# A change to a kernel

A Trainium2 kernel in Tile. Each change is traced through the code before it is run; then its result is given, and at the end why.

## The inputs

From the reference program:

~~~python
D_MODEL = 1024
BATCH = 1
SEQ = 2048
DEPTH = 1
CTX_LEN = 256
GRID_W = 64
EXPAND = 2
D_MIX = EXPAND * D_MODEL
D_S5 = D_MIX // 2
D_LRU = D_MIX - D_S5
S5_GROUP = 16
S5_GROUPS = D_S5 // S5_GROUP
S5_STATE = 64
LRU_HEADS = 16
LRU_HEAD_DIM = D_LRU // LRU_HEADS
LRU_C = 8.0
CONV_W = 4
CONV_PAD = (1, 2)
N_DIR = 2
EPS = 1e-6
kernel_name = "hybrid_s5_rglru_prefix_block"
~~~

The reference program's inputs, by name, type and shape:

~~~text
x: float32 [1, 2048, 1024]
c: float32 [1, 1024]
ctx: float32 [1, 256, 1024]
c_ctx: float32 [1024]
w_mod: float32 [1, 1024, 3072]
b_mod: float32 [1, 3072]
norm_g: float32 [1, 1024]
w_in: float32 [1, 1024, 4096]
s5_a_re: float32 [1, 2, 64, 64]
s5_a_im: float32 [1, 2, 64, 64]
s5_log_step: float32 [1, 2, 64]
s5_b_re: float32 [1, 2, 64, 64, 16]
s5_b_im: float32 [1, 2, 64, 64, 16]
s5_c_re: float32 [1, 2, 64, 16, 64]
s5_c_im: float32 [1, 2, 64, 16, 64]
s5_d: float32 [1, 1024]
s5_w_glu: float32 [1, 1024, 1024]
s5_b_glu: float32 [1, 1024]
lru_conv_w: float32 [1, 4, 1024]
lru_conv_b: float32 [1, 1024]
lru_w_a: float32 [1, 2, 16, 64, 64]
lru_b_a: float32 [1, 2, 1024]
lru_w_x: float32 [1, 2, 16, 64, 64]
lru_b_x: float32 [1, 2, 1024]
lru_lam: float32 [1, 2, 1024]
w_out: float32 [1, 2048, 1024]
final_g: float32 [1024]
~~~

## The kernel

This version passes the check below. Parts that the changes do not touch are left out, as marked.

~~~python
import math
from contextlib import ExitStack
from itertools import chain, islice
import concourse.bass as bass
import concourse.tile as tile
from concourse import mybir
from concourse.masks import make_identity
F32 = mybir.dt.float32
F32R = mybir.dt.float32r
AF = mybir.ActivationFunctionType
ALU = mybir.AluOpType
PSUM = bass.MemoryType.PSUM
DRAM = bass.MemoryType.DRAM
P = 128
D = 1024
KT = 8
L = 2048
LC = 256
ROWS = 32
EPS = 1e-6
G = 64
NCH = 144
T = 16
TWO_PI = 2.0 * math.pi
def merge(main, *sides):
    acc = [0.0] * len(sides)
    for _ in main:
        for i, (gen, rate) in enumerate(sides):
            acc[i] += rate
            while acc[i] >= 1.0:
                acc[i] -= 1.0
                next(gen, None)
RT = {}
def drain(gen):
    if gen is not None:
        for _ in gen:
            pass
class Block:
    def __init__(self, tc, ios):
        self.tc, self.nc = tc, tc.nc
        self.io = ios
    def constants(self, cp):
        nc, io = self.nc, self.io
        self.ident = cp.tile([P, P], F32, name="ident")
        make_identity(nc, self.ident)
        self.eps = cp.tile([P, 1], F32, name="eps")
        nc.vector.memset(self.eps, EPS)
        self.col = {}
    def columns(self, cp, tmp, rows, eng, silu=False):
        nc = self.nc
        n = sum(k for _, k in rows)
        st = tmp.tile([P, P], F32, tag="vst", bufs=2, name="vst")
# ... lines 53 to 58 left out
        ps = self.psT.tile([P, 512], F32, tag="t", name="psv")
        nc.tensor.transpose(ps[:, :n], st[:n, :], self.ident[:n, :n])
        ct = cp.tile([P, n], F32, name=f"vcol{n}")
        nc.vector.tensor_copy(out=ct, in_=ps[:, :n])
        off = 0
        for name, k in rows:
            self.col[name] = ct[:, off:off + k]
            off += k
    def vectors(self, cp, tmp):
        self.columns(cp, tmp, [("norm_g", 8), ("b_mod", 24), ("lru_conv_w", 32), ("lru_conv_b", 8), ("lru_b_a", 16),
                               ("lru_b_x", 16), ("lru_lam", 16), ("s5_b_glu", 8)], self.nc.gpsimd)
    def flat(self, name):
        ap = self.io[name]
        nd = len(ap.shape)
        if nd == 1:
            return ap
        names = " ".join("abcdef"[:nd])
        return ap.rearrange(f"{names} -> ({names})")
    def lam_consts(self, cp, tmp):
        nc, v = self.nc, self.nc.vector
        lam = self.col["lru_lam"]
        t = lambda n: tmp.tile([P, 16], F32, name=n)
        ab, z, s, s2, acc, mx = (t(n) for n in ("lab", "lz", "ls", "ls2", "lacc", "lmx"))
# ... lines 82 to 95 left out
        self.c8h = cp.tile([P, 16], F32, name="c8h")
        self.nc8 = cp.tile([P, 16], F32, name="nc8")
        v.tensor_scalar(out=self.c8h, in0=acc, scalar1=4.0, scalar2=None, op0=ALU.mult)
        v.tensor_scalar(out=self.nc8, in0=acc, scalar1=-8.0, scalar2=None, op0=ALU.mult)
    def adaln(self, cp, tmp):
        nc, v = self.nc, self.nc.vector
        wm = self.io["w_mod"].rearrange("o (k p) n -> p (o k) n", p=P)
        sc = self.cond = cp.tile([P, KT, 2], F32, name="cond")
        v.tensor_copy(out=sc[:, :, 0], in_=self.col["c"])
        v.tensor_copy(out=sc[:, :, 1], in_=self.col["c_ctx"])
        ps2 = self.psG.tile([P, 512], F32, tag="g", name="psm2")
        pm = ps2[:, :32].rearrange("p (j s) -> p j s", s=2)
        prev = None
        for ch in range(9):
            row = None
            if ch < 8:
                w = tmp.tile([P, KT, 256], F32, tag="wmod", bufs=3, name="wmod")
                nc.sync.dma_start(out=w, in_=wm[:, :, ch * 256:(ch + 1) * 256])
                ps = self.psM.tile([P, 512], F32, tag="mm", name="psm")
                for k in range(KT):
                    nc.tensor.matmul(ps[0:2, :256], lhsT=sc[:, k, :], rhs=w[:, k, :], start=(k == 0), stop=(k == KT - 1))
                row = tmp.tile([2, 256], F32, tag="modrow", bufs=2, name="modrow")
# ... lines 118 to 123 left out
        self.ga = cp.tile([P, 2, KT], F32, name="ga")
        self.sh = cp.tile([P, 2, KT], F32, name="sh")
        bm = self.col["b_mod"]
        for s in range(2):
            v.tensor_add(out=self.sh[:, s, :], in0=pm[:, 0:8, s], in1=bm[:, 0:8])
            v.tensor_add(out=self.ga[:, s, :], in0=pm[:, 8:16, s], in1=bm[:, 8:16])
            v.scalar_tensor_tensor(out=self.ga[:, s, :], in0=self.ga[:, s, :], scalar=1.0,
                                   in1=self.col["norm_g"], op0=ALU.add, op1=ALU.mult)
    def gate_row(self, pool, tmp):
        nc, v = self.nc, self.nc.vector
        wm = self.io["w_mod"].rearrange("o (k p) n -> p (o k) n", p=P)
        self.gt = pool.tile([P, D], F32, name="gt")
        ones = tmp.tile([1, P], F32, name="ones")
        row = tmp.tile([1, D], F32, name="gtrow")
        v.memset(ones, 1.0)
        nc.sync.dma_start(out=row, in_=self.io["b_mod"][0:1, 2 * D:3 * D])
        for n in range(8):
            w = self.wp.tile([P, KT, P], F32, tag="wraw", bufs=2, name="wgt")
            nc.sync.dma_start(out=w, in_=wm[:, :, 2 * D + n * P:2 * D + (n + 1) * P])
            ps = self.psT.tile([P, 512], F32, tag="t", name="psg")
            for k in range(KT):
                nc.tensor.matmul(ps[0:1, :P], lhsT=self.cond[:, k, 0:1], rhs=w[:, k, :],
                                 start=(k == 0), stop=(k == KT - 1))
            yield
            sl = slice(n * P, (n + 1) * P)
            v.tensor_add(out=row[:, sl], in0=ps[0:1, :P], in1=row[:, sl])
        for n in range(2):
            sl = slice(n * 512, (n + 1) * 512)
            ps = self.psT.tile([P, 512], F32, tag="t", name="psg2")
            nc.tensor.matmul(ps, lhsT=ones, rhs=row[:, sl], start=True, stop=True)
            nc.scalar.copy(out=self.gt[:, sl], in_=ps)
            yield
    def xhat(self, tmp, new, srcs, s, act):
        nc, v = self.nc, self.nc.vector
        n = len(srcs)
        xs = []
        rs = tmp.tile([P, 4], F32, tag="rs", bufs=3, name="rs")
        for i, src in enumerate(srcs):
            x = tmp.tile([P, D], F32, tag="xrow", bufs=6 if not act else 4, name="xrow")
            src(x)
            sq = tmp.tile([P, D], mybir.dt.bfloat16, tag="xf", bufs=2, name="sq")
            nc.scalar.activation(out=sq, in_=x, func=AF.Square, accum_out=rs[:, i:i + 1])
            xs.append(x)
        nc.scalar.activation(out=rs[:, :n], in_=rs[:, :n], func=AF.Sqrt, scale=1.0 / D, bias=self.eps)
        v.reciprocal(out=rs[:, :n], in_=rs[:, :n])
        for i, x in enumerate(xs):
            if act:
                nc.scalar.activation(out=x, in_=x, func=AF.Copy, scale=rs[:, i:i + 1])
            else:
                v.tensor_scalar(out=x, in0=x, scalar1=rs[:, i:i + 1], scalar2=None, op0=ALU.mult)
        yield
        w = n * P
        hi, lo = new()
        for k in range(KT):
            ps = self.psT.tile([P, 512], F32, tag="t", name="pst")
            for i in range(n):
                nc.tensor.transpose(ps[:, i * P:(i + 1) * P], xs[i][:, k * P:(k + 1) * P], self.ident)
            xf = tmp.tile([P, 512], F32, tag="xf", bufs=2, name="xf")
            nc.scalar.activation(out=xf[:, :w], in_=ps[:, :w], func=AF.Identity, bias=self.sh[:, s, k:k + 1],
                                 scale=self.ga[:, s, k:k + 1])
            if act:
                nc.scalar.copy(out=hi[:, k, :w], in_=xf[:, :w])
            else:
                v.tensor_copy(out=hi[:, k, :w], in_=xf[:, :w])
            v.tensor_sub(out=lo[:, k, :w], in0=xf[:, :w], in1=hi[:, k, :w])
            if k % 4 == 3:
                yield
    def xrows(self, q, i):
        def load(t):
            xv = self.io["x"].rearrange("o (r c) d -> c (o r) d", c=64)
            self.nc.sync.dma_start(out=t, in_=xv[16 * q + 4 * i:16 * q + 4 * i + 4])
        return load
    def ctxrows(self, i):
        def load(t):
            self.nc.sync.dma_start(out=t, in_=self.io["ctx"][0, i * P:(i + 1) * P, :])
        return load
    def wblock(self, pool, src, copy):
        nc = self.nc
        lo = pool.tile([P, KT, P], F32R, tag="wlo", bufs=2, name="wlo")
        hi = pool.tile([P, KT, P], F32R, tag="whi", bufs=2, name="whi")
        raw = pool.tile([P, KT, P], F32, tag="wraw", bufs=2, name="wraw")
        nc.sync.dma_start(out=raw, in_=src)
        copy(out=hi, in_=raw)
        nc.vector.tensor_sub(out=lo, in0=raw, in1=hi)
        return hi, lo
    def mm3(self, ps, whi, wlo, xhi, xlo, kt=KT):
        nc = self.nc
        for k in range(kt):
            nc.tensor.matmul(ps, lhsT=whi(k), rhs=xhi(k), start=(k == 0), stop=False)
            nc.tensor.matmul(ps, lhsT=whi(k), rhs=xlo(k), start=False, stop=False)
            nc.tensor.matmul(ps, lhsT=wlo(k), rhs=xhi(k), start=False, stop=(k == kt - 1))
    def projections(self, half, kinds):
        nc = self.nc
        win = self.io["w_in"].rearrange("o (k p) n -> p (o k) n", p=P)
        base = {"u_s5": 0, "g_s5": D, "u_lru": 2 * D, "g_lru": 3 * D}
        def weights(kind, b):
            cs = base[kind] + b * P
            return self.wblock(self.wp, win[:, :, cs:cs + P], nc.vector.tensor_copy if half else nc.scalar.copy)
        blocks = [(kind, b) for group in kinds for b in range(8) for kind in group]
        w = weights(*blocks[0])
        for i, (kind, b) in enumerate(blocks):
            whi, wlo = w
            tiles = [2 * half, 2 * half + 1]
            if half == 0 and kind[0] == "u":
                tiles = ["c"] + tiles
            r = slice(b * P, (b + 1) * P)
            if kind == "u_s5":
                off = 16 if half == 0 else 0
                st = self.stp.tile([P, T, 64 + off], F32, tag="st4", bufs=2, name="zst")
            elif kind == "g_s5":
                st = self.stp.tile([P, T, 64], F32, tag="st4", bufs=2, name="gst")
            for tl in tiles:
                n = 256 if tl == "c" else 512
                xh, xl = self.xh[tl]
                ps = self.psM.tile([P, 512], F32, tag="mm", name="pp")
                self.mm3(ps[:, :n], lambda k: whi[:, k, :], lambda k: wlo[:, k, :],
                         lambda k: xh[:, k, :n], lambda k: xl[:, k, :n])
                if kind in ("u_lru", "g_lru"):
                    o = self.stp.tile([P, 512], F32, tag="st2", bufs=3, name="ust")
                    if kind == "u_lru":
                        nc.scalar.copy(out=o[:, :n], in_=ps[:, :n])
                        pos = 0 if tl == "c" else LC + tl * 512
                        nc.scalar.dma_start(out=self.U[r, pos:pos + n], in_=o[:, :n])
                    else:
                        nc.scalar.activation(out=o, in_=ps, func=AF.Silu)
                        nc.scalar.dma_start(out=self.GL[r, tl * 512:tl * 512 + 512], in_=o)
                elif kind == "u_s5":
                    if tl == "c":
                        nc.scalar.copy(out=st[:, ::-1, 0:16], in_=ps[:, :256].rearrange("p (c j) -> p j c", j=T))
                    else:
                        o = off + (tl % 2) * 32
                        nc.scalar.copy(out=st[:, ::-1, o:o + 32], in_=ps.rearrange("p (j r) -> p j r", j=T))
                else:
                    o = (tl % 2) * 32
                    nc.scalar.activation(out=st[:, :, o:o + 32], in_=ps.rearrange("p (j r) -> p j r", j=T),
                                         func=AF.Silu)
                if tl == tiles[0] and i + 1 < len(blocks):
                    w = weights(*blocks[i + 1])
                yield
            if kind == "u_s5":
                cs = slice(80, NCH) if half else slice(0, 80)
                for kt in range(2):
                    nc.sync.dma_start(out=self.ZU[kt, r, :, cs], in_=st[:, kt * 8:kt * 8 + 8, :])
            elif kind == "g_s5":
                nc.scalar.dma_start(out=self.GS[half][r], in_=st)
    def lru_weights(self, lp, b):
        nc = self.nc
        gw = lp.tile([P, 2, 2, P], F32, tag="gw", bufs=2, name="gw")
        nc.gpsimd.memset(gw[0:64, :, :, 64:128], 0.0)
        nc.gpsimd.memset(gw[64:128, :, :, 0:64], 0.0)
        for w, name in enumerate(("lru_w_a", "lru_w_x")):
            for e in range(2):
                src = self.io[name][0, :, 2 * b + e].rearrange("d i j -> i d j")
                nc.sync.dma_start(out=gw[e * 64:(e + 1) * 64, :, w, e * 64:(e + 1) * 64], in_=src)
        return gw
    def lru(self, lp):
        nc, v = self.nc, self.nc.vector
        X0 = LC + 3
        N = X0 + L
        tl_x = [(X0 + i * 512, 512) for i in range(4)]
        cw, cb = self.col["lru_conv_w"], self.col["lru_conv_b"]
        c_, x_ = slice(0, LC), slice(X0, N)
        rows = lambda b: slice(b * P, (b + 1) * P)
        def load(b):
            gw = self.lru_weights(lp, b)
            ut = lp.tile([P, N + 3], F32, tag="ut", bufs=1, name="ut")
            nc.gpsimd.memset(ut[:, 0:1], 0.0)
            nc.gpsimd.memset(ut[:, LC + 1:LC + 4], 0.0)
            nc.gpsimd.memset(ut[:, N + 1:N + 3], 0.0)
            nc.sync.dma_start(out=ut[:, 1:1 + LC], in_=self.U[rows(b), 0:LC])
            nc.sync.dma_start(out=ut[:, X0 + 1:X0 + 1 + L], in_=self.U[rows(b), LC:])
            return gw, ut
        def conv(b, ut):
            xc = lp.tile([P, N], F32, tag="xc", bufs=1, name="xc")
            nc.scalar.activation(out=xc, in_=ut[:, 1:1 + N], func=AF.Identity, bias=cb[:, b:b + 1],
                                 scale=cw[:, 8 + b:9 + b])
            for k in (0, 2, 3):
                v.scalar_tensor_tensor(out=xc, in0=ut[:, k:k + N], scalar=cw[:, k * 8 + b:k * 8 + b + 1],
                                       in1=xc, op0=ALU.mult, op1=ALU.add)
            return xc
        def gates(b, d, gw, xc):
            rr = lp.tile([P, N], F32, tag="rr", bufs=2, name="rr")
            gi = lp.tile([P, N], F32, tag="gi", bufs=3, name="gi")
            bias = [self.col[n][:, d * 8 + b:d * 8 + b + 1] for n in ("lru_b_a", "lru_b_x")]
            for o, n in [(0, X0)] + (tl_x if d == 0 else tl_x[::-1]):
                for w, dst in ((0, rr), (1, gi)):
                    ps = self.psG.tile([P, 512], F32, tag="g", name="pg")
                    nc.tensor.matmul(ps[:, :n], lhsT=gw[:, d, w, :], rhs=xc[:, o:o + n], start=True, stop=True)
                    nc.scalar.activation(out=dst[:, o:o + n], in_=ps[:, :n], func=AF.Sigmoid, bias=bias[w])
                yield rr, gi
        def decay(b, d, rr):
            aa = lp.tile([P, N], F32, tag="aa", bufs=2, name="aa")
            dc = slice(d * 8 + b, d * 8 + b + 1)
            nc.scalar.activation(out=aa, in_=rr, func=AF.Exp, scale=self.nc8[:, dc])
            nc.scalar.activation(out=rr, in_=rr, func=AF.Tanh, scale=self.c8h[:, dc])
            return aa
        def root(rr):
            nc.scalar.activation(out=rr, in_=rr, func=AF.Sqrt)
        def inject(rr, gi, aa):
            v.scalar_tensor_tensor(out=rr, in0=aa, scalar=1.0, in1=rr, op0=ALU.add, op1=ALU.mult)
            v.tensor_mul(out=gi, in0=gi, in1=rr)
        def scan(d, gi, aa):
            f = (lambda t, s: t[:, s]) if d == 0 else (lambda t, s: t[:, s][:, ::-1])
            init = gi[:, LC - 1:LC] if d == 0 else gi[:, 0:1]
            v.tensor_tensor_scan(out=f(gi, c_), data0=f(aa, c_), data1=f(gi, c_), initial=0.0,
                                 op0=ALU.mult, op1=ALU.add)
            v.tensor_tensor_scan(out=f(gi, x_), data0=f(aa, x_), data1=f(gi, x_), initial=init,
                                 op0=ALU.mult, op1=ALU.add)
        gw, ut = load(0)
        xc = conv(0, ut)
        yield from range(10)
        for b in range(8):
            if b < 7:
                gw2, ut = load(b + 1)
            for rf, gf in gates(b, 0, gw, xc):
                yield
            af = decay(b, 0, rf)
            v.tensor_mul(out=gf, in0=gf, in1=xc)
            yield from range(5)
            root(rf)
            yield from range(3)
            for i, (rb, gb) in enumerate(gates(b, 1, gw, xc)):
                yield
                if i == 1:
                    inject(rf, gf, af)
                if i == 4:
                    scan(0, gf, af)
            ab = decay(b, 1, rb)
            v.tensor_mul(out=gb, in0=gb, in1=xc)
            yield from range(5)
            if b < 7:
                gw, xc = gw2, conv(b + 1, ut)
            root(rb)
            yield from range(7)
            inject(rb, gb, ab)
            scan(1, gb, ab)
            v.tensor_add(out=gb[:, x_], in0=gb[:, x_], in1=gf[:, x_])
            yo = lp.tile([P, T, 4, ROWS], F32, tag="rr", bufs=2, name="yo")
            for q in range(4):
                g = lp.tile([P, 512], F32, tag="gl", bufs=2, name="gl")
                nc.sync.dma_start(out=g, in_=self.GL[rows(b), q * 512:(q + 1) * 512])
                v.tensor_mul(out=yo[:, :, q, :],
                             in0=gb[:, X0 + q * 512:X0 + (q + 1) * 512].rearrange("p (j r) -> p j r", j=T),
                             in1=g.rearrange("p (j r) -> p j r", j=T))
            nc.gpsimd.dma_start(out=self.YL[rows(b), :], in_=yo.rearrange("p j q r -> p (j q r)"))
            yield
    def s5_params(self, sp, tmp):
        nc, v = self.nc, self.nc.vector
        S, B3 = [P, G], [P, G, T]
        tt = lambda n: tmp.tile(S, F32, tag="prm_" + n, bufs=1, name="prm_" + n)
        raw = {}
        for nm in ("s5_a_re", "s5_a_im"):
            st = tmp.tile([G, 2, 64], F32, tag="prm_st", bufs=2, name="prm_st")
            nc.sync.dma_start(out=st, in_=self.io[nm][0].rearrange("d g n -> g d n"))
            ps = self.psT.tile([P, 512], F32, tag="t", name="psp")
# ... lines 379 to 392 left out
        MAGIC = 12582912.0
# ... lines 394 to 407 left out
        self.PR = sp.tile([P, G, T], F32, name="PR")
        self.PI = sp.tile([P, G, T], F32, name="PI")
        QR = tmp.tile([P, T + 1, G], F32, name="QR")
        QI = tmp.tile([P, T + 1, G], F32, name="QI")
# ... lines 412 to 415 left out
        ta = tmp.tile([P, 8, G], F32, name="ta")
# ... lines 417 to 431 left out
        self.A16 = self.cp.tile([P, 2, 2, G], F32, name="A16")
# ... lines 433 to 437 left out
        cR, cI, a1R, a1I = (sp.tile(S, F32, name=n) for n in ("cR", "cI", "a1R", "a1I"))
# ... lines 439 to 456 left out
        self.CE = sp.tile([P, 3] + B3[1:], F32, name="CE")
        self.WE = sp.tile([P, G, 3, T], F32, name="WE")
        bR, bI = self.WE[:, :, 0], self.WE[:, :, 1]
        for nm, t in (("s5_b_re", bR), ("s5_b_im", bI)):
            for d in range(2):
                nc.sync.dma_start(out=t[d * 64:(d + 1) * 64], in_=self.io[nm][0, d].rearrange("g n h -> n g h"))
        for nm, q, sign in (("s5_c_re", 0, 1.0), ("s5_c_im", 1, -1.0)):
            tv = self.CE[:, q].rearrange("p (a b) h -> p a (b h)", b=8)
            for half in range(2):
                st = self.stp.tile([P, 512], F32, tag="st2", bufs=3, name="cst").rearrange(
                    "p (a d n) -> p a d n", a=4, d=2)
                for d in range(2):
                    src = self.io[nm][0, d, half * 32:(half + 1) * 32].rearrange("(a b) h n -> (b h) a n", b=8)
                    nc.sync.dma_start(out=st[:, :, d, :], in_=src)
                ps = self.psG.tile([P, 512], F32, tag="g", name="psc")
                for a in range(4):
# ... lines 473 to 476 left out
        self.BR, self.BI = sp.tile(B3, F32, name="BR"), sp.tile(B3, F32, name="BI")
        def cmul(oR, oI, sR, sI, xR, xI, t):
            sR, sI = (s.unsqueeze(2).to_broadcast(B3) for s in (sR, sI))
            v.tensor_mul(out=oR, in0=xR, in1=sR)
            v.tensor_mul(out=t, in0=xI, in1=sI)
            v.tensor_sub(out=oR, in0=oR, in1=t)
            v.tensor_mul(out=oI, in0=xI, in1=sR)
            v.tensor_mul(out=t, in0=xR, in1=sI)
            v.tensor_add(out=oI, in0=oI, in1=t)
# ... lines 486 to 490 left out
    def s5_tables(self, tp):
        nc, v = self.nc, self.nc.vector
        bb = [tp.tile([P, 2, 2, 2, T], F32, name=f"bblk{i}") for i in range(3)]
        for t in bb:
            v.memset(t, 0.0)
        def product(o, sh, pR, pI, x, xsw):
            t = tp.tile(sh, F32, tag="ot", bufs=1, name="ot")
            v.tensor_mul(out=o, in0=pR, in1=x)
            v.tensor_mul(out=t, in0=pI, in1=xsw)
            v.tensor_add(out=o, in0=o, in1=t)
        def outputs(gq):
            E = tp.tile([P, 2, 4, T, T], F32, tag="E", bufs=2, name="E")
            gs = slice(4 * gq, 4 * gq + 4)
            sh = [P, 4, T, T]
            pR, pI = (p[:, gs, :].unsqueeze(3).to_broadcast(sh) for p in (self.PR, self.PI))
            for c in range(2):
                x, xsw = (self.CE[:, i, gs, :].unsqueeze(2).to_broadcast(sh) for i in (c, c + 1))
                product(E[:, c], sh, pR, pI, x, xsw)
            nc.gpsimd.dma_start(out=self.ED[gq], in_=E.rearrange("p c g i h -> p (c g i h)"))
            return E
        def inputs(gp, W, kt):
            gs = slice(2 * gp, 2 * gp + 2)
            sh = [P, 2, 2 * T, 8]
            pR, pI = (p[:, gs, kt * 8:kt * 8 + 8].unsqueeze(2).to_broadcast(sh) for p in (self.PR, self.PI))
            x, xsw = (self.WE[:, gs, i:i + 2, :].rearrange("p g c h -> p g (c h)").unsqueeze(3).to_broadcast(sh)
                      for i in (1, 0))
            product(W[:, kt].rearrange("p g c h j -> p g (c h) j"), sh, pR, pI, x, xsw)
        def transposed(gp, W):
            Wt = tp.tile([P, 2, 2, 2, P], F32, tag="Wt", bufs=2, name="Wt")
            for g in range(2):
                ps = self.psT.tile([P, 512], F32, tag="t", name="psw")
# ... lines 522 to 530 left out
        def masked(gp):
            gs = slice(2 * gp, 2 * gp + 2)
            blk = bb[gp % 3]
            for c, src in ((0, self.BR), (1, self.BI)):
                for d in range(2):
                    nc.scalar.copy(out=blk[d * 64:(d + 1) * 64, c, :, d, :], in_=src[d * 64:(d + 1) * 64, gs, :])
            return blk
        def lags(E, blk):
            ps = self.psG.tile([P, 512], F32, tag="g", name="psk")
            pk = ps[:, :128].rearrange("p (a g d h) -> p a g d h", a=2, g=2, d=2)
            for a in range(2):
                for g in range(2):
                    for c in range(2):
                        nc.tensor.matmul(pk[:, a, g], lhsT=E[:, c, g, a * 8:a * 8 + 8, :].rearrange("p i h -> p (i h)"),
                                         rhs=blk[:, c, g], start=(c == 0), stop=(c == 1))
            return pk
        def keep(gp, pk, kt_sb):
            q = (gp % 2) * 2
            for a in range(2):
                v.tensor_copy(out=kt_sb[:, a, :, q:q + 2, :], in_=pk[:, a].rearrange("p g d h -> p d g h"))
        def rows(kt_sb):
            ps = self.psG.tile([P, 512], F32, tag="g", name="psk2")
            for a in range(2):
                nc.tensor.transpose(ps[:, a * P:(a + 1) * P], kt_sb[:, a].rearrange("p d g h -> p (d g h)"), self.ident)
            z = ps[0:64, 256:272]
            lag0 = lambda a, d: kt_sb[:, a, d].rearrange("p g h -> p (g h)")
            nc.tensor.matmul(z, lhsT=lag0(0, 0), rhs=self.ident[:, 0:16], start=True, stop=False)
            nc.tensor.matmul(z, lhsT=lag0(1, 1), rhs=self.ident[:, 112:128], start=False, stop=True)
            kk = self.stp.tile([P, 512], F32, tag="st2", bufs=3, name="kk")[:, :256]
            nc.scalar.copy(out=kk, in_=ps[:, :256])
            return z, kk
        def store(g0, z, kk):
            k0 = tp.tile([64, T], F32, tag="k0", bufs=2, name="k0")
            v.scalar_tensor_tensor(out=k0, in0=self.dmask, scalar=self.d64[:, g0 // 4:g0 // 4 + 1], in1=z,
                                   op0=ALU.mult, op1=ALU.add)
            kd = self.KD[g0:g0 + 4]
            nc.gpsimd.dma_start(out=kd[:, :, 0:15, :].rearrange("g h l k -> (g h) (l k)"), in_=kk[64:128, 0:240])
            nc.gpsimd.dma_start(out=kd[:, :, 16:31, :].rearrange("g h l k -> (g h) (l k)"), in_=kk[0:64, 16:256])
            nc.gpsimd.dma_start(out=kd[:, :, 15, :].rearrange("g h k -> (g h) k"), in_=k0)
        kt_sb = last = quad = None
        made = {}
        for gp in range(G // 2 + 3):
# ... lines 573 to 583 left out
            if gp < G // 2:
# ... lines 585 to 587 left out
                E = E4[:, :, gp % 2 * 2:gp % 2 * 2 + 2]
            yield
            if pg >= 0 and pg < G // 2:
                if pg % 2 == 0:
                    kt_sb = tp.tile([P, 2, 2, 4, T], F32, tag="kts", bufs=2, name="kts")
# ... lines 593 to 595 left out
            if gp < G // 2:
                W = tp.tile([P, 2, 2, 2, T, 8], F32, tag="W", bufs=3, name="W")
# ... lines 598 to 603 left out
    def s5_skip(self, cp, tmp):
        nc, v = self.nc, self.nc.vector
        st = tmp.tile([16, 64], F32, name="dst")
        nc.sync.dma_start(out=st, in_=self.flat("s5_d").rearrange("(a b) -> a b", b=64))
        ps = self.psT.tile([P, 512], F32, tag="t", name="psd")
        nc.tensor.transpose(ps[:64, :16], st, self.ident[:16, :16])
        self.d64 = cp.tile([64, 16], F32, name="d64")
        v.tensor_copy(out=self.d64, in_=ps[:64, :16])
        self.dmask = cp.tile([64, T], F32, name="dmask")
        v.tensor_reduce(out=self.dmask, in_=self.ident[0:64, 0:64].rearrange("p (g h) -> p h g", h=T),
                        axis=mybir.AxisListType.X, op=ALU.add)
    def s5_inputs(self, gp, zt, hb):
        nc = self.nc
        for gl in range(32):
            g = hb * 32 + gl
            gi = gl % 2
            if gi == 0:
                u = self.load_u(gp, g)
                w = gp.tile([P, 2, 2, 2, P], F32, tag="t2", bufs=2, name="wt")
                nc.sync.dma_start(out=w.rearrange("p g k c m -> p g (k c m)"),
                                  in_=self.WD[g:g + 2].rearrange("g p a -> p g a"))
            ps = self.psM.tile([P, 512], F32, tag="mm", name="pw")
            pw = ps[:, :2 * NCH].rearrange("p (c n) -> p c n", c=2)
            for c in range(2):
                for kt in range(2):
                    nc.tensor.matmul(pw[:, c, :], lhsT=w[:, gi, kt, c, :], rhs=u[:, kt, gi, :],
                                     start=(kt == 0), stop=(kt == 1))
            z = zt[:, :, gl, :]
            nc.scalar.copy(out=z[0:64, :, 1:17], in_=pw[0:64, :, 0:16])
            nc.scalar.copy(out=z[64:128, :, 1:17][:, :, ::-1], in_=pw[64:128, :, 0:16])
            src = pw[:, :, 16:].rearrange("p c (q r) -> p c q r", q=4)
            nc.scalar.copy(out=z[0:64, :, 17:145].rearrange("p c (r q) -> p c q r", q=4), in_=src[0:64])
            nc.scalar.copy(out=z[64:128, :, 17:145][:, :, ::-1].rearrange("p c (r q) -> p c q r", q=4),
                           in_=src[64:128])
            yield
    def load_u(self, gp, g):
        nc = self.nc
        u = gp.tile([P, 2, 2, NCH], F32, tag="u", bufs=3, name="u")
        for kt in range(2):
            src = self.ZU[kt, g * 16:(g + 2) * 16].rearrange("(g h) j c -> (h j) g c", g=2)
            nc.sync.dma_start(out=u[:, kt], in_=src)
        return u
    def s5_scan(self, sp, zt, hb):
# ... lines 647 to 650 left out
        for s in range(NCH):
            cur, nxt = zt[:, :, :, s], zt[:, :, :, s + 1]
            p1 = sp.tile([P, 2, 32], F32, tag=f"p1{hb}", bufs=2, name="p1")
            p2 = sp.tile([P, 2, 32], F32, tag=f"p2{hb}", bufs=2, name="p2")
# ... lines 655 to 659 left out
    def s5_outputs(self, gp, zt, hb):
        nc = self.nc
        for gl in range(32):
            g = hb * 32 + gl
            gi = gl % 2
            if gi == 0:
                u = self.load_u(gp, g)
                e = gp.tile([P, 2, 2, T, T], F32, tag="t2", bufs=2, name="et")
                src = self.ED[g // 4].rearrange("p (c a) -> p c a", c=2)[:, :, g % 4 * 256:g % 4 * 256 + 512]
                nc.sync.dma_start(out=e.rearrange("p c g j h -> p c (g j h)"), in_=src)
                ps = self.psM.tile([P, 512], F32, tag="mm", name="py")
                py = ps.rearrange("p (g a n) -> p g a n", g=2, a=2)
            m = gp.tile([P, 2, T, T], F32, tag="mt", bufs=3, name="mt")
# ... lines 673 to 676 left out
            h = gp.tile([P, 2, P], F32, tag="h", bufs=2, name="h")
# ... lines 678 to 688 left out
            if gi == 1:
                y = gp.tile([P, 4, P], F32, tag="y", bufs=2, name="y")
# ... lines 691 to 694 left out
    def wfull(self, pool, rp, src, tag, out, gate=False):
        nc = self.nc
        hi = pool.tile([P, KT, D], F32R, tag=tag + "hi", bufs=1, name=tag + "hi")
        lo = pool.tile([P, KT, D], F32R, tag=tag + "lo", bufs=1, name=tag + "lo")
        out += [hi, lo]
        for k in range(KT):
            raw = rp.tile([P, D], F32, tag="wfraw", bufs=1, name="wfraw")
            nc.sync.dma_start(out=raw, in_=src[k * P:(k + 1) * P, :])
            if gate:
                nc.vector.tensor_mul(out=raw, in0=raw, in1=self.gt)
            nc.scalar.copy(out=hi[:, k, :], in_=raw)
            nc.vector.tensor_sub(out=lo[:, k, :], in0=raw, in1=hi[:, k, :])
            yield
    def tok_rows(self, ap, j):
        return ap.rearrange("(r q j) d -> j q r d", q=4, j=T)[j]
    def out_lru(self, op, wl):
        nc, v = self.nc, self.nc.vector
        whi, wlo = wl
        x = self.io["x"].rearrange("o t d -> (o t) d")
        for j in range(T):
            hi, lo = self.split_rows(op, "yl", self.YL.rearrange("(b p) t -> p b t", p=P)[:, :, j * P:(j + 1) * P], P)
            ht = op.tile([P, D], F32, tag="hres", bufs=2, name="hres")
            nc.sync.dma_start(out=ht, in_=self.tok_rows(x, j))
            self.out_tile(op, hi, lo, whi, wlo, ht)
            nc.gpsimd.dma_start(out=self.HP[j], in_=ht)
            yield
    def split_rows(self, op, tag, src, n):
        nc = self.nc
        raw = op.tile([P, KT, n], F32, tag=tag + "r", bufs=1, name=tag + "r")
        hi = op.tile([P, KT, n], F32R, tag=tag + "h", bufs=2, name=tag + "h")
        lo = op.tile([P, KT, n], F32R, tag=tag + "l", bufs=2, name=tag + "l")
        nc.sync.dma_start(out=raw, in_=src)
        nc.scalar.copy(out=hi, in_=raw)
        nc.vector.tensor_sub(out=lo, in0=raw, in1=hi)
        return hi, lo
    def out_tile(self, op, hi, lo, whi, wlo, ht):
        v = self.nc.vector
        for n in range(2):
            cs = slice(n * 512, (n + 1) * 512)
            ps = self.psM.tile([P, 512], F32, tag="mm", name="po")
            self.mm3(ps, lambda k: hi[:, k, :], lambda k: lo[:, k, :],
                     lambda k: whi[:, k, cs], lambda k: wlo[:, k, cs])
            v.tensor_add(out=ht[:, cs], in0=ps, in1=ht[:, cs])
    def glu(self, op, wg):
# ... lines 739 to 741 left out
        ZD = self.ZD.rearrange("(b p) j c -> p b (j c)", p=P)
        N = 256
        def load(jp):
            y = op.tile([P, KT, N], F32, tag="y3", bufs=3, name="y3")
            for b in range(8):
                for j in range(2):
                    nc.sync.dma_start(out=y[:, b, j * P:(j + 1) * P], in_=self.YT[b * 8:(b + 1) * 8, jp * 2 + j])
            return y
        nxt = self.split(op, load(0))
        for jp in range(8):
            y, yh, yl = nxt
            gs = op.tile([P, 2, KT, 2, 64], F32, tag="gs", bufs=1, name="gs")
# ... lines 754 to 756 left out
            for b in range(8):
                ps = self.psM.tile([P, 512], F32, tag="mm", name="pgl")
# ... lines 759 to 763 left out
                sg = op.tile([P, N], F32, tag="sg", bufs=2, name="sg")
# ... lines 765 to 773 left out
    def split(self, op, y):
        yh = op.tile([P, KT, 256], F32R, tag="yh", bufs=2, name="yh")
        yl = op.tile([P, KT, 256], F32R, tag="yl", bufs=2, name="yl")
        for h in range(2):
            hs = slice(h * 4, h * 4 + 4)
            self.nc.scalar.copy(out=yh[:, hs], in_=y[:, hs])
            self.nc.vector.tensor_sub(out=yl[:, hs], in0=y[:, hs], in1=yh[:, hs])
        return y, yh, yl
    def tail(self, op, hp, ws):
        nc, v = self.nc, self.nc.vector
        whi, wlo = ws
        fg = hp.tile([P, D], F32, name="fg")
        nc.sync.dma_start(out=fg, in_=self.flat("final_g").unsqueeze(0).to_broadcast([P, D]))
        out = self.io["out"].rearrange("o t d -> (o t) d")
        ZD = self.ZD.rearrange("(b p) j c -> p b (j c)", p=P)
        def load(jp):
            y = op.tile([P, KT, 256], F32, tag="y3", bufs=3, name="y3")
            nc.sync.dma_start(out=y, in_=ZD[:, :, jp * 256:(jp + 1) * 256])
            return y
        def rows(j):
            ht = hp.tile([P, D], F32, tag="ht", bufs=4, name="ht")
            nc.sync.dma_start(out=ht, in_=self.HP[j])
            return ht
# ... lines 797 to 799 left out
        for jp in range(8):
            _, yh, yl = nxt
            for i in range(2):
# ... lines 803 to 812 left out
                ot = hp.tile([P, D], F32, tag="ot", bufs=2, name="ot")
                ss = hp.tile([P, 1], F32, tag="fss", bufs=2, name="fss")
# ... lines 815 to 820 left out
    def build(self):
        tc, nc = self.tc, self.nc
        with ExitStack() as es:
            pool = lambda st, name, side="left", **k: st.enter_context(
                tc.tile_pool(name=name, bufs=k.pop("bufs", 1), **({} if "space" in k else {"side": side}), **k))
            dp = pool(es, "dram", space=DRAM)
            dt = lambda n, s: dp.tile(s, F32, name=n)
# ... lines 828 to 843 left out
            with ExitStack() as eP, ExitStack() as eL:
# ... lines 845 to 847 left out
                def new(pl, q):
                    def make():
                        n = LC if q == "c" else 512
                        self.xh[q] = tuple(pl().tile([P, KT, n], F32R, name=f"x{q}{i}") for i in "hl")
                        return self.xh[q]
                    return make
                xrows = lambda q: [self.xrows(q, i) for i in range(4)]
                with ExitStack() as eA, ExitStack() as eS:
# ... lines 856 to 883 left out
                    def prepare():
                        self.spb = pool(eS, "spb", "right")
                        yield from par
                        with ExitStack() as eT:
                            yield from self.s5_tables(pool(eT, "tp", "right"))
                        eS.close()
                        xb = pool(eP, "xb", "right")
                        with ExitStack() as eT:
                            tx = pool(eT, "tx2", "right")
                            for q in (2, 3):
                                yield from self.xhat(tx, new(lambda: xb, q), xrows(q), 0, True)
                    side = prepare()
                    merge(self.projections(0, (("u_lru",), ("u_s5",), ("g_lru",), ("g_s5",))), [side, RT.get("A", 1.0)])
                    drain(side)
                fp = pool(es, "fp")
                proj = self.projections(1, (("u_lru", "g_lru"), ("u_s5",), ("g_s5",)))
                with ExitStack() as eL:
                    lp = pool(eL, "lp")
                    lru = self.lru(lp)
                    gate = self.gate_row(fp, lp)
                    merge(islice(proj, RT.get("B0", 10)), [gate, 1.0])
                    drain(gate)
                    merge(islice(proj, RT.get("B1", 44)), [lru, RT.get("LR", 6.5)])
                    drain(lru)
                with ExitStack() as e3:
                    gp = pool(e3, "gp")
                    zts = []
                    def states(h):
                        zts.append(pool(e3, f"zp{h}").tile([P, 2, 32, NCH + 1], F32, name=f"z{h}"))
                        return self.s5_inputs(gp, zts[h], h)
                    sin = states(0)
                    merge(proj, [sin, RT.get("I0", 2.5)])
                    eP.close()
                    drain(sin)
                    sin = states(1)
                    scans = [self.s5_scan(gp, zts[h], h) for h in range(2)]
                    outs = [self.s5_outputs(gp, zts[h], h) for h in range(2)]
                    wg = []
                    with ExitStack() as eO:
                        wlp = pool(eO, "wlp", "right")
                        wl = []
                        load = self.wfull(wlp, wlp, self.io["w_out"][0, D:2 * D, :], "wl", wl, True)
                        merge(sin, [load, 0.4], [scans[0], RT.get("S0", 1.5)])
                        drain(load)
                        op = pool(eO, "op", "right")
                        side = self.out_lru(op, wl)
                        merge(scans[0], [side, RT.get("O1", 0.08)])
                        merge(scans[1], [outs[0], RT.get("Z0", 0.25)], [side, RT.get("O2", 0.02)])
                        drain(outs[0])
                        merge(islice(outs[1], 18), [side, RT.get("O3", 0.4)])
                        drain(side)
                    wgp = pool(eW, "wgp", "right")
                    load = self.wfull(wgp, pool(e3, "wgr"), self.io["s5_w_glu"][0], "wg", wg)
                    merge(outs[1], [load, 0.7])
                    drain(load)
            with eW, ExitStack() as e4:
                ws = []
# ... lines 941 to 945 left out
_INS = ["x", "c", "ctx", "c_ctx", "w_mod", "b_mod", "norm_g", "w_in", "s5_a_re", "s5_a_im", "s5_log_step",
        "s5_b_re", "s5_b_im", "s5_c_re", "s5_c_im", "s5_d", "s5_w_glu", "s5_b_glu", "lru_conv_w", "lru_conv_b",
        "lru_w_a", "lru_b_a", "lru_w_x", "lru_b_x", "lru_lam", "w_out", "final_g"]
_OUTS = [((1, 2048, 1024), "float32")]
def kernel(**inputs):
# ... lines 951 to 957 left out
    for name in _INS:
        a = _np.ascontiguousarray(inputs[name])
        arrays[f"in_{name}_dram"] = a
        ios[name] = nc.dram_tensor(f"in_{name}_dram", a.shape, _mybir.dt.from_np(a.dtype), kind="ExternalInput").ap()
    shape, dtype = _OUTS[0]
    ios["out"] = nc.dram_tensor("out_0_dram", shape, _mybir.dt.from_np(_np.dtype(dtype)), kind="ExternalOutput").ap()
# ... lines 964 to 968 left out
~~~

## The check

Each version is built for the chip and then run in the instruction-level simulator with its race detector on. The run must end, and the outputs must be finite and agree with the reference within bounds. A version can fail by a data race, a semaphore race, a deadlock, NaN or inf, wrong values, a read of memory that it has not written, or a refusal by the build. The simulator fills memory that was never written with NaN and refuses most reads of bytes that still belong to an earlier tile. Tile gives a tile its slot at its first write; tiles of one tag take their slots in the order in which the code first writes them, while other ready work may be reordered; a deadlock over slots is found when the kernel is built.

## Change 1, to the kernel above

~~~diff
--- before.py
+++ after.py
@@ -134,7 +134,7 @@
         wm = self.io["w_mod"].rearrange("o (k p) n -> p (o k) n", p=P)
         self.gt = pool.tile([P, D], F32, name="gt")
         ones = tmp.tile([1, P], F32, name="ones")
-        row = tmp.tile([1, D], F32, name="gtrow")
+        row = self.stp.tile([P, T, 80], F32, tag="st4", bufs=2, name="gtrow").rearrange("p a b -> p (a b)")[0:1, :D]
         v.memset(ones, 1.0)
         nc.sync.dma_start(out=row, in_=self.io["b_mod"][0:1, 2 * D:3 * D])
         for n in range(8):
@@ -239,13 +239,17 @@
                 self.mm3(ps[:, :n], lambda k: whi[:, k, :], lambda k: wlo[:, k, :],
                          lambda k: xh[:, k, :n], lambda k: xl[:, k, :n])
                 if kind in ("u_lru", "g_lru"):
-                    o = self.stp.tile([P, 512], F32, tag="st2", bufs=3, name="ust")
+                    o = self.stp.tile([P, 512], F32, tag="st2", bufs=2, name="ust")
                     if kind == "u_lru":
                         nc.scalar.copy(out=o[:, :n], in_=ps[:, :n])
                         pos = 0 if tl == "c" else LC + tl * 512
                         nc.scalar.dma_start(out=self.U[r, pos:pos + n], in_=o[:, :n])
                     else:
-                        nc.scalar.activation(out=o, in_=ps, func=AF.Silu)
+                        if half:
+                            nc.scalar.activation(out=o, in_=ps, func=AF.Sigmoid)
+                            nc.vector.tensor_mul(out=o, in0=ps, in1=o)
+                        else:
+                            nc.scalar.activation(out=o, in_=ps, func=AF.Silu)
                         nc.scalar.dma_start(out=self.GL[r, tl * 512:tl * 512 + 512], in_=o)
                 elif kind == "u_s5":
                     if tl == "c":
@@ -284,6 +288,7 @@
         cw, cb = self.col["lru_conv_w"], self.col["lru_conv_b"]
         c_, x_ = slice(0, LC), slice(X0, N)
         rows = lambda b: slice(b * P, (b + 1) * P)
+        big = lambda tag, n: lp.tile([P, N], F32, tag=tag, bufs=n, name=tag)
         def load(b):
             gw = self.lru_weights(lp, b)
             ut = lp.tile([P, N + 3], F32, tag="ut", bufs=1, name="ut")
@@ -294,78 +299,78 @@
             nc.sync.dma_start(out=ut[:, X0 + 1:X0 + 1 + L], in_=self.U[rows(b), LC:])
             return gw, ut
         def conv(b, ut):
-            xc = lp.tile([P, N], F32, tag="xc", bufs=1, name="xc")
+            xc = big("xc", 1)
             nc.scalar.activation(out=xc, in_=ut[:, 1:1 + N], func=AF.Identity, bias=cb[:, b:b + 1],
                                  scale=cw[:, 8 + b:9 + b])
             for k in (0, 2, 3):
                 v.scalar_tensor_tensor(out=xc, in0=ut[:, k:k + N], scalar=cw[:, k * 8 + b:k * 8 + b + 1],
                                        in1=xc, op0=ALU.mult, op1=ALU.add)
             return xc
-        def gates(b, d, gw, xc):
-            rr = lp.tile([P, N], F32, tag="rr", bufs=2, name="rr")
-            gi = lp.tile([P, N], F32, tag="gi", bufs=3, name="gi")
+        def gates(b, d, gw, xc, rr, gi):
             bias = [self.col[n][:, d * 8 + b:d * 8 + b + 1] for n in ("lru_b_a", "lru_b_x")]
             for o, n in [(0, X0)] + (tl_x if d == 0 else tl_x[::-1]):
                 for w, dst in ((0, rr), (1, gi)):
-                    ps = self.psG.tile([P, 512], F32, tag="g", name="pg")
+                    pool, tag = ((self.psG, "g"), (self.psT, "t"))[w]
+                    ps = pool.tile([P, 512], F32, tag=tag, name="pg")
                     nc.tensor.matmul(ps[:, :n], lhsT=gw[:, d, w, :], rhs=xc[:, o:o + n], start=True, stop=True)
                     nc.scalar.activation(out=dst[:, o:o + n], in_=ps[:, :n], func=AF.Sigmoid, bias=bias[w])
-                yield rr, gi
-        def decay(b, d, rr):
-            aa = lp.tile([P, N], F32, tag="aa", bufs=2, name="aa")
-            dc = slice(d * 8 + b, d * 8 + b + 1)
-            nc.scalar.activation(out=aa, in_=rr, func=AF.Exp, scale=self.nc8[:, dc])
-            nc.scalar.activation(out=rr, in_=rr, func=AF.Tanh, scale=self.c8h[:, dc])
-            return aa
-        def root(rr):
-            nc.scalar.activation(out=rr, in_=rr, func=AF.Sqrt)
-        def inject(rr, gi, aa):
-            v.scalar_tensor_tensor(out=rr, in0=aa, scalar=1.0, in1=rr, op0=ALU.add, op1=ALU.mult)
-            v.tensor_mul(out=gi, in0=gi, in1=rr)
-        def scan(d, gi, aa):
-            f = (lambda t, s: t[:, s]) if d == 0 else (lambda t, s: t[:, s][:, ::-1])
-            init = gi[:, LC - 1:LC] if d == 0 else gi[:, 0:1]
-            v.tensor_tensor_scan(out=f(gi, c_), data0=f(aa, c_), data1=f(gi, c_), initial=0.0,
-                                 op0=ALU.mult, op1=ALU.add)
-            v.tensor_tensor_scan(out=f(gi, x_), data0=f(aa, x_), data1=f(gi, x_), initial=init,
-                                 op0=ALU.mult, op1=ALU.add)
+                yield
+        def finish(b, aa, gi, tt):
+            for d in range(2):
+                v.scalar_tensor_tensor(out=tt[d], in0=aa[d], scalar=1.0, in1=tt[d], op0=ALU.add, op1=ALU.mult)
+                v.tensor_mul(out=gi[d], in0=gi[d], in1=tt[d])
+                yield
+                f = (lambda t, s: t[:, s]) if d == 0 else (lambda t, s: t[:, s][:, ::-1])
+                init = tt[d][:, LC - 1:LC] if d == 0 else tt[d][:, 0:1]
+                v.tensor_tensor_scan(out=f(tt[d], c_), data0=f(aa[d], c_), data1=f(gi[d], c_), initial=0.0,
+                                     op0=ALU.mult, op1=ALU.add)
+                v.tensor_tensor_scan(out=f(tt[d], x_), data0=f(aa[d], x_), data1=f(gi[d], x_), initial=init,
+                                     op0=ALU.mult, op1=ALU.add)
+                yield
+            v.tensor_add(out=tt[1][:, x_], in0=tt[1][:, x_], in1=tt[0][:, x_])
+            yo = big("rr", 3)[:, :L].rearrange("p (j q r) -> p j q r", j=T, q=4)
+            for q in range(4):
+                g = lp.tile([P, 512], F32, tag="gl", bufs=1, name="gl")
+                nc.sync.dma_start(out=g, in_=self.GL[rows(b), q * 512:(q + 1) * 512])
+                v.tensor_mul(out=yo[:, :, q, :],
+                             in0=tt[1][:, X0 + q * 512:X0 + (q + 1) * 512].rearrange("p (j r) -> p j r", j=T),
+                             in1=g.rearrange("p (j r) -> p j r", j=T))
+            nc.gpsimd.dma_start(out=self.YL[rows(b), :], in_=yo.rearrange("p j q r -> p (j q r)"))
+            yield
         gw, ut = load(0)
         xc = conv(0, ut)
-        yield from range(10)
+        yield
+        prev = iter(())
         for b in range(8):
             if b < 7:
                 gw2, ut = load(b + 1)
-            for rf, gf in gates(b, 0, gw, xc):
-                yield
-            af = decay(b, 0, rf)
-            v.tensor_mul(out=gf, in0=gf, in1=xc)
-            yield from range(5)
-            root(rf)
-            yield from range(3)
-            for i, (rb, gb) in enumerate(gates(b, 1, gw, xc)):
-                yield
-                if i == 1:
-                    inject(rf, gf, af)
-                if i == 4:
-                    scan(0, gf, af)
-            ab = decay(b, 1, rb)
-            v.tensor_mul(out=gb, in0=gb, in1=xc)
-            yield from range(5)
+            rr, gi, tt = [], [], []
+            for d in range(2):
+                rr.append(big("rr", 3))
+                gi.append(big("gi", 3))
+                for i, _ in enumerate(gates(b, d, gw, xc, rr[d], gi[d])):
+                    if i % 2 == 0:
+                        next(prev, None)
+                    yield
+            drain(prev)
+            for d in range(2):
+                tt.append(big("tt", 2))
+                nc.scalar.activation(out=tt[d], in_=rr[d], func=AF.Tanh, scale=self.c8h[:, d * 8 + b:d * 8 + b + 1])
+            for d in range(2):
+                v.tensor_mul(out=gi[d], in0=gi[d], in1=xc)
+            yield
+            for d in range(2):
+                nc.scalar.activation(out=rr[d], in_=rr[d], func=AF.Exp, scale=self.nc8[:, d * 8 + b:d * 8 + b + 1])
+            yield
             if b < 7:
                 gw, xc = gw2, conv(b + 1, ut)
-            root(rb)
-            yield from range(7)
-            inject(rb, gb, ab)
-            scan(1, gb, ab)
-            v.tensor_add(out=gb[:, x_], in0=gb[:, x_], in1=gf[:, x_])
-            yo = lp.tile([P, T, 4, ROWS], F32, tag="rr", bufs=2, name="yo")
-            for q in range(4):
-                g = lp.tile([P, 512], F32, tag="gl", bufs=2, name="gl")
-                nc.sync.dma_start(out=g, in_=self.GL[rows(b), q * 512:(q + 1) * 512])
-                v.tensor_mul(out=yo[:, :, q, :],
-                             in0=gb[:, X0 + q * 512:X0 + (q + 1) * 512].rearrange("p (j r) -> p j r", j=T),
-                             in1=g.rearrange("p (j r) -> p j r", j=T))
-            nc.gpsimd.dma_start(out=self.YL[rows(b), :], in_=yo.rearrange("p j q r -> p (j q r)"))
+            yield
+            for d in range(2):
+                nc.scalar.activation(out=tt[d], in_=tt[d], func=AF.Sqrt)
+            yield
+            yield
+            prev = finish(b, rr, gi, tt)
+        for _ in prev:
             yield
     def s5_params(self, sp, tmp):
         nc, v = self.nc, self.nc.vector
@@ -463,7 +468,7 @@
         for nm, q, sign in (("s5_c_re", 0, 1.0), ("s5_c_im", 1, -1.0)):
             tv = self.CE[:, q].rearrange("p (a b) h -> p a (b h)", b=8)
             for half in range(2):
-                st = self.stp.tile([P, 512], F32, tag="st2", bufs=3, name="cst").rearrange(
+                st = self.stp.tile([P, 512], F32, tag="st2", bufs=2, name="cst").rearrange(
                     "p (a d n) -> p a d n", a=4, d=2)
                 for d in range(2):
                     src = self.io[nm][0, d, half * 32:(half + 1) * 32].rearrange("(a b) h n -> (b h) a n", b=8)
@@ -556,7 +561,7 @@
             lag0 = lambda a, d: kt_sb[:, a, d].rearrange("p g h -> p (g h)")
             nc.tensor.matmul(z, lhsT=lag0(0, 0), rhs=self.ident[:, 0:16], start=True, stop=False)
             nc.tensor.matmul(z, lhsT=lag0(1, 1), rhs=self.ident[:, 112:128], start=False, stop=True)
-            kk = self.stp.tile([P, 512], F32, tag="st2", bufs=3, name="kk")[:, :256]
+            kk = self.stp.tile([P, 512], F32, tag="st2", bufs=2, name="kk")[:, :256]
             nc.scalar.copy(out=kk, in_=ps[:, :256])
             return z, kk
         def store(g0, z, kk):
~~~

### Trace

1. Hunks in order.
 - `gate_row`: `row` becomes a view of a `self.stp` tile, tag "st4" (bufs 2), cut to `[0:1, :D]`.
 - `projections`: "st2" bufs go from 3 to 2. For half 1, `g_lru` uses Sigmoid plus a vector multiply in place of Silu.
 - `lru`: a `big` helper for [P, 2307] F32 tiles. Tags become "rr" 3, "gi" 3, "tt" 2, "xc" 1; "aa" disappears and "gl" drops to 1. `gates` alternates PSUM tags "g" and "t". `finish` is a new generator that runs block b's ending inside block b+1's gates. The yields are recounted.
 - `cst` and `kk`: "st2" bufs 2.

2. Space. N = 256 + 3 + 2048 = 2307, or 9228 bytes per partition. "rr", "gi" and "aa" held 7 tiles; "rr", "gi" and "tt" hold 8, so +9228. Savings: "gl" 2048, "st2" 2048, `gtrow` 4096, together 8192. Growth is about 1 KiB. Some of the pools are opened in left-out lines, so no total can be formed.

3. Does `gtrow` collide with `zst`/`gst` in "st4"? The tile is 16·80 = 1280 floats, the size `zst` already has in half 0, and D = 1024 fits. The DMA writes all 1024 elements on partition 0 before `row[:, sl]` is read. In half 1 the first 16 blocks are `u_lru`/`g_lru`, two items each, so "st4" is not wanted until item 33. `gate_row` has 8 + 2 yields and is drained after item 10. The slot sequence old `gst`, `gtrow`, `zst` has no cycle.

4. Is the multiply legal and right? `nc.vector.tensor_mul(out=o, in0=ps, in1=o)` has one PSUM input; the Trainium skill, on PSUM, allows a VectorE instruction at most one tensor input from there. x·sigmoid(x) equals Silu. Tile orders the read of `o` after the Sigmoid write. "st2" with two slots holds one tile per trip, released by its DMA. This closes.

5. "rr" slots, order of first writes. In block b `next(prev)` runs at i = 0, 2, 4 for each d, six calls against five yields of `finish`: inject 0, scan 0, inject 1 during d=0; scan 1, then add and `yo`, during d=1. The sequence is rr0(b), rr1(b), yo(b-1).
 - b=1: rr0(1) takes the third slot. rr1(1) needs rr0(0), last read by scan 0, issued at d=0, i=2. yo(0) needs rr1(0), last read by scan 1, issued at d=1, i=0.
 - b=2: rr0(2) takes yo(0)'s slot after its store.
 Every release precedes the request, so no deadlock here.

6. "gi" and "tt". gi0(b) takes the slot of gi1(b-2), and gi1(b) that of gi0(b-1), last read by scan 0. `drain(prev)` stands before `tt.append(big("tt", 2))`, so both old tt tiles have had their last readers issued. `rr, gi, tt = [], [], []` rebinds names while the suspended `finish` keeps its own lists. "xc" is rewritten only after the gates and the `gi` products. "gl" with one slot serialises load and multiply.

7. Arithmetic. Tanh is read from `rr` before Exp overwrites it; tt = sqrt(tanh), then (a + 1)·tt, giving sqrt(1 - a²) as before. `init` is read from tt column 255, or column 0 for the reversed scan, which the context scan just wrote. `yo` splits 2048 as 16·4·32. All agree with the old version.

8. `load(b + 1)` reads `self.U[rows(b), LC:]`, all 2048 columns. Half 1 writes columns 1280 to 2303 in `projections(1)`. Does each write still come before its read in the code's trace? In half 1, u_lru(b) is block 2b, items 4b+1 and 4b+2, so load(b+1) needs item 4b+6 issued. Pacing is `merge(islice(proj, 44), [lru, 6.5])` after ten items; `RT = {}` is printed, so the default holds unless an unseen line sets it.

9. Old pacing: 10 initial yields and 31 per block (5+5+3+5+5+7+1). load(b+1) ran at pull 11 + 31b, merge step ceil((11+31b)/6.5). For b=4, pull 135 is step 21, item 31, against 22 needed. There was ample margin.

10. New pacing: one initial yield, then 10 gate yields and 5 more, 15 per block. load(b+1) runs at pull 2 + 15b; after merge step s, floor(6.5s) pulls have been made.
 - b=0: pull 2, step 1, item 11; needs 6.
 - b=2: pull 32, step 5, item 15; needs 14.
 - b=3: pull 47, step 8, item 18; needs 18, with nothing to spare.
 - b=4: pull 62, step 10 (58 pulls after step 9, 65 after step 10), item 20; needs 22.
 Items 19 and 20 are g_lru(4). u_lru(5), items 21 and 22, has not been issued. `load(5)` therefore reads `U[640:768, 1280:2304]` before any instruction writes it.

11. Could Tile reorder the read behind the write? Tile tracks dependencies in trace order, so a later write becomes a write after this read and is held behind it. Half 0 wrote only columns up to 1279. The allocation of `U` is in left-out lines, and nothing printed fills those columns earlier. Later blocks fall further behind: b=5 is pull 77, step 12, item 22, against 26.

12. Consequence. Never-written bytes hold NaN, so `ut` for block 5 carries NaN into `conv`, the gate matmuls and the scans, then `YL`. The order is fixed by the trace, hence certain on every schedule. No build refusal, deadlock or race was found ahead of it. The forecast is NaN on the way to the output, rooted in an unwritten read; a report naming that read itself is the close second.

Verdict before the run: it produces NaN or inf (chance of passing: 5 in 100).

### Result

The version produced NaN or inf.

~~~text
NonfiniteError: U_57 has 131072 nan elements, 50%
~~~

## Trying a fix

Step 10 found this fault. `U_57` names the DRAM tensor `U`; 131072 is 128 rows by the 1024 columns that half 1 writes, and 50% is their share of the 2048 columns that `load` reads. The `merge` rate must match the change's shorter yield schedule.

~~~diff
--- before.py
+++ after.py
@@ -909,5 +909,5 @@
                     merge(islice(proj, RT.get("B0", 10)), [gate, 1.0])
                     drain(gate)
-                    merge(islice(proj, RT.get("B1", 44)), [lru, RT.get("LR", 6.5)])
+                    merge(islice(proj, RT.get("B1", 44)), [lru, RT.get("LR", 3.0)])
                     drain(lru)
                 with ExitStack() as e3:
~~~

At 3 pulls a step, `load(b + 1)` at pull 2 + 15b meets items 11, 16, 21, 26, 31, 36 and 41 for b = 0 to 6, against 6, 10, 14, 18, 22, 26 and 30 needed. The last `GL` read, at pull 126, falls at step 42, item 52, after item 32. Tile sizes and the order inside `lru` stay unchanged. The remaining risk is a wrong value that the NaN stop hid, or a slot conflict from the new interleaving; both look small. Chance of passing: 90 in 100.

The patched version passed the check.

The run confirms that a lower merge rate removes the NaN; it does not test the `GL` order separately, and the patched version was not run on a chip. The patch cures the fault: every half 1 write of `U` is now traced before the load that reads it. It gives up the faster advance of `lru` against `proj`, which now takes 42 merge steps. A longer first `islice` would be another place to mend.

## Why change 1 failed

The deciding rule is Tile's: it takes dependencies in trace order, so a write traced later cannot feed an earlier read. Before the change the same pacing lines were protected by 31 pulls per block: load(5) came at pull 135, step 21, item 31.

The same rule covers a second fault, which the code shows and no run reported: at the failing pacing `finish(7)` reads `GL` before g_lru(7) has been traced.

A chip would be harmed too (not run): the read fetches whatever DRAM held.

The trace in hindsight. Step 10 decided it, and its rows hold when recounted. The result settles step 11's doubt about left-out lines: nothing fills those columns of `U` earlier. On step 12's choice, the class NaN was right, but the place was the one it ranked second: the report names the read of `U` itself, and the run stopped there, so no NaN was seen on the way through `conv` to `YL`. Steps 2 and 3 rested partly on left-out pool lines; the failing version was built and ran as far as a read of `U`, which shows that they fit.

The trace did not name the second fault: at the failing pacing `finish(7)` reads `GL` at pull 126, step 20, item 30, while g_lru(7) is items 31 and 32.

To carry over. When a change alters the yields of a merged generator, or the rate or item counts of the merge, recount each read against the item of the other generator that writes those bytes, because these counts together fix the trace order that Tile obeys.
